# A change to a kernel

A Trainium2 kernel in Tile for eight cores. Each change is traced through the code before it is run; then its result is given, and at the end why.

## The inputs

From the reference program:

~~~python
D_MODEL = 1024
BATCH = 1
SEQ = 1024
DEPTH = 2
N_META = 16
GRID_W = 64
N_MIXERS = 3
RMS_EPS = 1e-6
NA_HEADS = 16
NA_HEAD_DIM = D_MODEL // NA_HEADS
WIN_H = 8
WIN_W = 16
COL_QBLOCK = WIN_W
COL_KBLOCK = 2 * WIN_W
GQA_Q_HEADS = 16
GQA_KV_HEADS = 4
GQA_HEAD_DIM = D_MODEL // GQA_Q_HEADS
Q_BLOCK = 128
ROPE_THETA = 10000.0
ML_HEADS = 4
ML_QK_DIM = D_MODEL // (2 * ML_HEADS)
ML_V_DIM = D_MODEL // ML_HEADS
ML_CHUNK = 64
FFN_RAW = -(-8 * D_MODEL // 3)
FFN_HIDDEN = -(-FFN_RAW // 256) * 256
kernel_name = 'hybrid_natten_gqa_mlstm_encoder'
_drawn_inputs = setup_float32
def setup_float32(seed: int = 0) -> dict:
    key = jax.random.key(0)
    ks = jax.random.split(key, 24)
    f32 = jnp.float32
    n_a = len(range(0, DEPTH, N_MIXERS))
    n_b = len(range(1, DEPTH, N_MIXERS))
    n_c = len(range(2, DEPTH, N_MIXERS))
    def w(k, shape, fan_in):
        return jax.random.normal(k, shape, f32) * (fan_in ** -0.5)
    def gain(k, shape):
        return 1.0 + 0.05 * jax.random.normal(k, shape, f32)
    gqa_cols = (GQA_Q_HEADS + 2 * GQA_KV_HEADS) * GQA_HEAD_DIM
    ml_cols = 2 * ML_HEADS * ML_QK_DIM + 2 * ML_HEADS * ML_V_DIM + 4 * ML_HEADS
    ib = 0.1 * jax.random.normal(ks[15], (n_c, 2, ML_HEADS), f32)
    fb = jnp.linspace(3.0, 6.0, ML_HEADS, dtype=f32) + 0.1 * jax.random.normal(ks[16], (n_c, 2, ML_HEADS), f32)
    c_gate_bias = jnp.stack([ib[:, 0], fb[:, 0], ib[:, 1], fb[:, 1]], axis=1)
    return {
        'x': jax.random.normal(ks[0], (BATCH, SEQ, D_MODEL), f32),
        'meta_tokens': jax.random.normal(ks[1], (N_META, D_MODEL), f32),
        'norm_mix': gain(ks[2], (DEPTH, D_MODEL)),
        'norm_ffn': gain(ks[3], (DEPTH, D_MODEL)),
        'norm_final': gain(ks[4], (D_MODEL,)),
        'a_w_qkv': w(ks[5], (n_a, D_MODEL, 3 * D_MODEL), D_MODEL),
        'a_rel_bias': 0.5 * jax.random.normal(ks[6], (n_a, NA_HEADS, 2 * WIN_H - 1, 2 * WIN_W - 1), f32),
        'a_meta_bias': 0.1 * jax.random.normal(ks[7], (n_a, NA_HEADS, N_META), f32),
        'a_w_o': w(ks[8], (n_a, D_MODEL, D_MODEL), D_MODEL),
        'b_w_qkv': w(ks[9], (n_b, D_MODEL, gqa_cols), D_MODEL),
        'b_q_norm': gain(ks[10], (n_b, GQA_HEAD_DIM)),
        'b_k_norm': gain(ks[11], (n_b, GQA_HEAD_DIM)),
        'b_w_o': w(ks[12], (n_b, D_MODEL, D_MODEL), D_MODEL),
        'c_w_in': w(ks[13], (n_c, D_MODEL, ml_cols), D_MODEL),
        'c_gate_bias': c_gate_bias,
        'c_out_norm': gain(ks[14], (n_c, ML_HEADS * ML_V_DIM)),
        'c_w_o': w(ks[17], (n_c, ML_HEADS * ML_V_DIM, D_MODEL), ML_HEADS * ML_V_DIM),
        'ffn_w1': w(ks[18], (DEPTH, D_MODEL, FFN_HIDDEN), D_MODEL),
        'ffn_w3': w(ks[19], (DEPTH, D_MODEL, FFN_HIDDEN), D_MODEL),
        'ffn_w2': w(ks[20], (DEPTH, FFN_HIDDEN, D_MODEL), FFN_HIDDEN),
    }
def setup_float32(seed=0):
    import zlib
    import numpy as np
    out = dict(_drawn_inputs(seed))
    spreads = {}
    factors = {'norm_mix': 3.271, 'a_meta_bias': 8.0, 'b_q_norm': 8.0, 'b_k_norm': 8.0}
    for name, (base, spread) in spreads.items():
        noise = np.random.default_rng([zlib.crc32(name.encode()), seed]).standard_normal(out[name].shape)
        drawn = base * np.exp(spread * noise) if base else spread * noise
        out[name] = __import__('jax').numpy.asarray(drawn.astype(out[name].dtype))
    for name, factor in factors.items():
        out[name] = (out[name] * factor).astype(out[name].dtype)
    return out
def setup_inputs():
    return {k: jnp.asarray(v).astype(jnp.bfloat16) for k, v in setup_float32(0).items()}
~~~

## The kernel

This version passes the check below. Parts that the changes do not touch are left out, as marked.

~~~python
import numpy as np
import ml_dtypes
import concourse.bass as bass
from concourse import mybir
from concourse.masks import make_identity
ALL = ("core_a", "core_b", "hbm")
BF, FH, F32 = mybir.dt.bfloat16, mybir.dt.float16, mybir.dt.float32
ACTF = mybir.ActivationFunctionType
ALU = mybir.AluOpType
AX = mybir.AxisListType
GROUPS = [list(range(8))]
EPS = 1e-6
NP = (64, 66)
# ... lines 14 to 16 left out
HT = (128, 128, 96)
# ... lines 18 to 26 left out
def _mask_table():
    out = np.zeros((128, 3, 736), np.float32)
    for v, (j, ks) in enumerate(((0, 0), (1, 8), (3, 32))):
        col = 0
        for half in range(2):
            nr, r0 = HALF_NR[half], HALF_R0[half]
            for g, i, xk in ((g, i, x) for g in range(4) for i in range(nr) for x in range(8)):
                    kr, kc = r0 + i, ks + 8 * g + xk
                    for p in range(128):
                        r, c = 8 * half + p // 16, 16 * j + p % 16
                        rs = min(max(r - 4, 0), 8)
                        qs = min(max(c - 8, 0), 48)
# ... lines 39 to 57 left out
def kernel(tc, ins, outs):
# ... lines 59 to 66 left out
    def after(later, earlier, info=SYNC):
# ... lines 68 to 75 left out
    ):
        nat_cm = tc.sbuf_pool(name="nat", bufs=1)
        nat = nat_cm.__enter__()
        def mm(dtype=F32, n=512):
            return pmm.tile([128, n], dtype, name="mm", tag="mm")
        def sa_(dtype=F32, n=512):
            return ps1.tile([128, n], dtype, name="s1", tag="s1")
        def sb_(dtype=F32, n=512):
            return ps2.tile([128, n], dtype, name="s2", tag="s2")
        turn = [0]
# ... lines 86 to 114 left out
        idb = per.tile([128, 128], BF, name="idb")
        nc.vector.tensor_copy(idb[:], idf[:])
        idh = per.tile([128, 128], FH, name="idh")
        nc.vector.tensor_copy(idh[:], idf[:])
        onesd = per.tile([128, 128], BF, name="onesd")
        nc.gpsimd.memset(onesd[:], 1.0 / 1024.0)
        epst = per.tile([128, 1], F32, name="epst")
# ... lines 122 to 125 left out
        hT = [per.tile([128, 8, n], F32, name=f"hT{p}") for p, n in enumerate(NP)]
        gT = per.tile([128, 40], F32, name="gT")
        xps = []
        for p in range(2):
            ps = pmm.tile([128, 512], BF, name="xps", tag="mm")
            for k in range(8):
                nc.tensor.transpose(ps[:, 64 * k:64 * k + 64], xt[p][:, k * 128:(k + 1) * 128], idb[0:64, 0:64])
            xps.append(ps)
        mps = ps1.tile([128, 64], BF, name="mps", tag="s1")
        nc.tensor.transpose(mps[:, 16:56], gn[:], idb[0:40, 0:40])
        for k in range(8):
            nc.tensor.transpose(mps[:, 2 * k:2 * k + 2], mt[0:2, k * 128:(k + 1) * 128], idb[0:2, 0:2])
        xv = [ps[:].rearrange("p (k t) -> p k t", k=8) for ps in xps]
        for ks in (slice(0, 4), slice(4, 8)):
            nc.vector.tensor_copy(hT[0][:, ks, :], xv[0][:, ks, :])
        nc.vector.tensor_copy(gT[:], mps[:, 16:56])
# ... lines 142 to 171 stand in the diff
            for _ in range(reps):
                nc.tensor.matmul(ps[:, 0:cols], lhsT=idb[:], rhs=rhs, start=True, stop=True)
# ... lines 174 to 187 stand in the diff
                                 start=k == 0, stop=k == 7)
            return ps[0:m, 0:4 * n].rearrange("d (r t) -> d r t", t=n)
        def residual(norm, g, terms):
            p, n = norm.p, norm.n
            ps = acc()
            for m in range(4):
                tl = terms(4 * g + m)
# ... lines 195 to 201 stand in the diff
            for _ in gen:
                pass
        def out_terms(w, ain):
            return lambda m: [(w[:, k, 128 * m:128 * m + 128], ain[:, k, :]) for k in range(8)]
# ... lines 206 to 219 stand in the diff
                return e
            def send(self, cc, sem, p, part):
                sl, mp = ((slice(0, 2), 128), (slice(2, 3), 96))[part]
                ga, gt = self.ga[p][0:mp, sl], self.gt[p][0:mp, sl]
                inc = cc.remote_dma_broadcast_einops(ga, gt, remote_sem=sem, rearrange="R p a S t -> S p a R t")
# ... lines 225 to 231 stand in the diff
                        load(e)
                    if t >= 1 and rh == 1:
# ... lines 234 to 251 stand in the diff
            r = residual(n1, 0, t1)
            next(r)
            n0.rstd()
            between(0, n0)
            run(r)
            run(residual(n1, 1, t1))
            n1.rstd()
            between(1, n1)
            behind()
        def gated(gate, out, in_):
            d = nc.sync.dma_start(out=out, in_=in_)
            if gate is not None:
                after(d, gate)
            return d
        def up_loads(i):
            w1 = per.tile([128, 8, 352], BF, name=f"w1_{i}", tag="w1")
            w3 = per.tile([128, 8, 352], BF, name=f"w3_{i}", tag="w3")
            return (w1, w3), [(w1[:], ins["ffn_w1"][i].rearrange("(k p) f -> p k f", p=128)),
                              (w3[:], ins["ffn_w3"][i].rearrange("(k p) f -> p k f", p=128))]
        def wo_loads(name, src):
            w = per.tile([128, 8, 1024], BF, name=name, tag="wo")
            sv = src[0].rearrange("(k p) f -> p k f", p=128)
            return w, [(w[:, k:k + 4], sv[:, k:k + 4]) for k in range(0, 8, 4)]
        def down_loads(i):
            w2 = per.tile([128, 3, 8, 1024], BF, name=f"w2_{i}", tag="w2")
            src = ins["ffn_w2"][i].rearrange("(r z) f -> z r f", z=352)
            return w2, [(w2[0:HT[t], t, r:r + 4], src[128 * t:128 * t + HT[t], r:r + 4]) for t in range(3) for r in (0, 4)]
        uall = new_uall()
        tflip = nat.tile([46, 63], BF, name="tflip")
        nc.gpsimd.tensor_scalar(tflip[:], tpad[:, ::-1], -1.0, 0.0, op0=ALU.mult, op1=ALU.add)
        nc.sync.dma_start(out=tpad_dram[:, :, :].rearrange("h r c -> (h r) c"), in_=tflip[:])
        with tc.collective(replica_groups=GROUPS, shared_outs=[uall[:]], sems=2) as cc:
            norms = [Norm(p, 0) for p in range(2)]
            for p in range(2):
                for g in range(2):
                    norms[p].squares(g)
                if p == 0:
                    norms[0].rstd()
# ... lines 290 to 296 stand in the diff
        td = tpad_dram[:, :, :]
        for a in range(8):
            src = bass.AP(td.tensor, (7 - a) * 63, [[1, 16], [1449, 2], [1, 993]])
            nc.sync.dma_start(out=mexp[16 * a:16 * a + 16, :, :], in_=src)
        msk = nat.tile([128, 3, 736], BF, name="msk")
        nc.sync.dma_start(out=msk[:], in_=mask_dram[:, :, :])
        nmb = nat.tile([128, 2, 16], BF, name="nmb")
        nc.gpsimd.tensor_scalar(nmb[:], mbb[:], -1.0, 0.0, op0=ALU.mult, op1=ALU.add)
        bia = nat.tile([128, 2, 4, 768], BF, name="bia")
        def bias_tile(eng, half, j, h):
# ... lines 307 to 313 left out
            dst = bia[:, h, j, off:off + nr * 32].rearrange("p (g a b) -> p g a b", g=4, b=8)
# ... lines 315 to 330 left out
        for p in range(2):
            for s in (2, 1, 0):
                for rh in range(2):
                    ps = project(uall, lambda k: wa[:, k, s, :], 128, p, rh)
                    c0, m0 = 512 * p + 256 * rh, 1024 + 8 * rh
# ... lines 336 to 339 left out
                    elif s == 0:
                        for h in range(2):
                            d = slice(64 * h, 64 * h + 64)
                            qv = qz[d, h, 512 * p:512 * p + 512].rearrange("d (j r c) -> d r j c", j=4, c=16)[:, 4 * rh:4 * rh + 4]
                            sv = ps[d, :, 0:64].rearrange("d r (j c) -> d r j c", c=16)
# ... lines 345 to 350 left out
                    else:
                        for half in range(2):
# ... lines 353 to 356 left out
                            q0, i0, cnt = rows[0][0], rows[0][1], len(rows)
                            dv = vT[half][:, :, i0:i0 + cnt, :].rearrange("d g r c -> d r g c")
                            sv = ps[:, q0:q0 + cnt, 0:64].rearrange("d r (g c) -> d r g c", c=8)
# ... lines 360 to 366 left out
        wo0, loads = wo_loads("wo_0", ins["a_w_o"])
# ... lines 368 to 370 left out
        w2, w2_loads = down_loads(0)
# ... lines 372 to 374 left out
        def v_chunks(half, jj):
            vf = vT[half][:].rearrange("d g r c -> d (g r c)")
            vps = sb_(FH, 1024)
            for j in (jj, jj + 1):
                base = KS[j] // 8 * HALF_NR[half] * 8
                for c, (c0, c1) in enumerate(chunks[half]):
                    o = (3 * (j - jj) + c) * 128
                    nc.tensor.transpose(vps[0:c1 - c0, o:o + 128], vf[:, base + c0:base + c1], idh[:])
                if half == 0:
                    o = (3 * (j - jj) + 2) * 128
                    nc.tensor.transpose(vps[96:112, o:o + 128], vTm[:], idh[:])
            vv = vps[:, 0:768].rearrange("p (j c d) -> p j c d", c=3, d=128)
            if half == 0:
                nc.vector.tensor_copy(vch[:, 0, jj:jj + 2, 0:2, :], vv[:, :, 0:2, :])
                nc.scalar.copy(vch[0:112, 0, jj:jj + 2, 2, :], vv[0:112, :, 2, :])
            else:
                nc.vector.tensor_copy(vch[:, 1, jj:jj + 2].rearrange("p j c d -> p (j c d)"), vps[:, 0:768])
        def v_meta():
            vps = sb_(FH, 1024)
# ... lines 394 to 409 stand in the diff
            if half == 2:
                nc.tensor.matmul(ps[0:16, 0:16], lhsT=qz[:, h, 1024:1040], rhs=kT[:, 1024:1040], start=True, stop=True)
                np_, n, bias = 16, 16, nmb[0:16, h, :]
            else:
                nr, r0 = HALF_NR[half], HALF_R0[half]
                np_, n = 128, nr * 32 + 16
                lq = qz[:, h, 512 * half + 128 * j:512 * half + 128 * j + 128]
                nc.tensor.matmul(ps[:, 0:nr * 32], lhsT=lq, rhs=kgrid[:, KS[j] // 8:KS[j] // 8 + 4, r0:r0 + nr, :], start=True, stop=True)
                nc.tensor.matmul(ps[:, nr * 32:n], lhsT=lq, rhs=kT[:, 1024:1040], start=True, stop=True)
                bias = bia[:, h, j, 368 * half:368 * half + n]
            z = nat.tile([128, 400], F32, name="z", bufs=3)
# ... lines 421 to 429 stand in the diff
            nc.vector.reciprocal(mx[0:np_, 3:4], mx[0:np_, 2:3])
            nc.gpsimd.tensor_scalar(pt[0:np_, 0:n], pt[0:np_, 0:n], mx[0:np_, 3:4], 0.0, op0=ALU.mult, op1=ALU.add)
        def key_chunks(half):
            return {0: ((0, 128), (128, 256), (256, 368)), 1: ((0, 128), (128, 256), (256, 384), (384, 400)), 2: ((0, 16),)}[half]
        def t_flip(i):
            half, j, h = tiles[i]
            pt, np_, n = pts.pop(i)
            pc = key_chunks(half)
            pps = sb_(FH, 1024)
            psb = nat.tile([128, 4, 128], FH, name="psb", bufs=3)
            psbs[i] = psb
            for c, (c0, c1) in enumerate(pc):
                nc.tensor.transpose(pps[0:c1 - c0, 128 * c:128 * c + np_], pt[0:np_, c0:c1], idh[0:np_, 0:np_])
            if half == 2:
                nc.vector.tensor_copy(psb[0:16, 0, 0:16], pps[0:16, 0:16])
                return
            lastn = pc[-1][1] - pc[-1][0]
            nf = len(pc) - 1
            nc.vector.tensor_copy(psb[:, 0:nf, :].rearrange("p a b -> p (a b)"), pps[:, 0:128 * nf])
            nc.scalar.copy(psb[0:lastn, nf, :], pps[0:lastn, 128 * nf:128 * nf + 128])
        def t_values(i):
# ... lines 451 to 457 left out
            nq = 16 if half == 2 else 128
# ... lines 459 to 462 left out
            if h == 1:
                if half == 2:
                    nc.scalar.copy(ao[1][:, :, 64:66], op[:, 0:16].rearrange("p (s t) -> p s t", t=2))
                else:
                    nc.scalar.copy(ao[half][:, :, 16 * j:16 * j + 16], op[:, 0:128].rearrange("p (s c) -> p s c", c=16))
        uall = new_uall()
        wb = per.tile([128, 8, 256], BF, name="wb")
        bsrc = ins["b_w_qkv"][0].rearrange("(k p) c -> p k c", p=128)
        kvh = pid // 2
        qkn = per.tile([2, 64], BF, name="qkn")
        w2_loads += [
# ... lines 474 to 477 left out
            (qkn[1:2, :], ins["b_k_norm"][:, :]),
        ]
        def ffn_load(e, k=2):
            for _ in range(k):
# ... lines 482 to 508 stand in the diff
                    send_heads(cc, cc.sems[0], ain[0], ao[0])
                if i in (14, 15):
                    run(residual(nm[0], i - 14, out_terms(wo0, ain[0])))
# ... lines 512 to 518 stand in the diff
                    gated(e, *w2_loads.pop(0))
            send_heads(cc, cc.sems[2], ain[1], ao[1])
            f = finish_mixer(cc, uall, up0, nm[1], wo0, ain[1])
        nat_cm.__exit__(None, None, None)
        gqa_cm = tc.sbuf_pool(name="gqa", bufs=1, reuse_waits="tile")
        gq_ = gqa_cm.__enter__()
        rope = gq_.tile([128, 2, 1040], F32, name="rope")
        w2_loads.append((rope[0:64], rope_dram[:, :, :]))
        ffn_rest(f, 3, ffn_load)
        assert not w2_loads
        wo1, loads = wo_loads("wo_1", ins["b_w_o"])
        up1, l2 = up_loads(1)
        late = loads + l2
        blk = gq_.tile([128, 128], BF, name="blk")
# ... lines 533 to 539 stand in the diff
        vaug = gq_.tile([128, 9, 128], FH, name="vaug")
        nc.gpsimd.memset(vaug[:, :, 64:128], 1.0)
        vT2 = gq_.tile([128, 1040], FH, name="vT2")
        qkT = sb_(BF, 512)
        nc.tensor.transpose(qkT[0:64, 0:2], qkn[0:2, :], idb[0:2, 0:2])
        gq = per.tile([128, 2], F32, name="gq")
        for half in range(2):
            d = slice(64 * half, 64 * half + 64)
            nc.vector.tensor_scalar(gq[d, 0:1], qkT[0:64, 0:1], 0.125, None, op0=ALU.mult)
            nc.vector.tensor_copy(gq[d, 1:2], qkT[0:64, 1:2])
        perm = gq_.tile([128, 128], FH, name="perm")
        pv, iv = (t[:].rearrange("p (g s c) -> p g s c", s=2, c=16) for t in (perm, idh))
        for b in range(2):
            nc.vector.tensor_copy(pv[:, :, b, :], iv[:, :, 1 - b, :])
        ropek = gq_.tile([64, 2, 1040], F32, name="ropek")
# ... lines 555 to 559 left out
        class Unit:
            def __init__(self, q, p, rh):
                self.q, self.p, self.rh, self.n = q, p, rh, NP[p]
                self.m = 128 if q else 64
                self.c0, self.w = 512 * p + 4 * rh * NP[p], 4 * NP[p]
            def project(self, uall):
                n, m, w = self.n, self.m, self.w
                cols = slice(0, 128) if self.q else slice(128, 256)
                self.ps = project(uall, lambda k: wb[:, k, cols], 128, self.p, self.rh).rearrange("d r t -> d (r t)")
                self.sq = wk.tile([128, 264], BF, name="rsq", bufs=2)
                self.gate = nc.scalar.activation(self.sq[0:m, 0:w], self.ps[0:m], ACTF.Square)
                tab = (rope if self.q else ropek)[0:m, :, self.c0:self.c0 + w]
                self.ab = gq_.tile([128, 2, 264], FH, name="rab", bufs=3)
                nc.vector.tensor_tensor(self.ab[0:m, :, 0:w], self.ps[0:m].unsqueeze(1).to_broadcast([m, 2, w]), tab, op=ALU.mult)
            def turn(self):
                m, w = self.m, self.w
                ss = sb_()
                nc.tensor.matmul(ss[0:m, 0:w], lhsT=blk[0:m, 0:m], rhs=self.sq[0:m, 0:w], start=True, stop=True)
                rl = gq_.tile([128, 264], F32, name="rrl", bufs=1)
                nc.scalar.activation(rl[0:m, 0:w], ss[0:m, 0:w], ACTF.Ln, bias=epst[0:m])
                self.rs = gq_.tile([128, 264], F32, name="rrs", bufs=2)
                nc.scalar.activation(self.rs[0:m, 0:w], rl[0:m, 0:w], ACTF.Exp, scale=-0.5)
                if not self.q:
                    nc.scalar.copy(vT2[64:128, self.c0:self.c0 + w], self.ps[64:128])
                self.rot = acc()
                nc.tensor.matmul(self.rot[0:m, 0:w], lhsT=idh[0:m, 0:m], rhs=self.ab[0:m, 0, 0:w], start=True, stop=False)
                nc.tensor.matmul(self.rot[0:m, 0:w], lhsT=perm[0:m, 0:m], rhs=self.ab[0:m, 1, 0:w], start=False, stop=True)
            def place(self):
                n, w = self.n, self.w
                if not self.q:
                    nc.vector.tensor_tensor(ka[0:64, self.c0:self.c0 + w], self.rot[0:64, 0:w], self.rs[0:64, 0:w], op=ALU.mult)
                    return
                rv, sv = (t[:, 0:w].rearrange("d (r t) -> d r t", t=n) for t in (self.rot, self.rs))
                for h in range(2):
# ... lines 594 to 694 stand in the diff
                warm(acc, 1)
            units[i - 1].turn()
            if i >= 2:
                units[i - 2].place()
            if i == 3:
                warm(acc, 6)
        units[4].place()
        units[5].turn()
        warm(acc, 2)
        vps = sb_(FH, 1024)
# ... lines 705 to 743 stand in the diff
        ffn_rest(f, 3)
        every = per.tile([64, 2, 2, 8, 512], BF, name="every", tag="uall")
# ... lines 746 to 765 stand in the diff
~~~

## The check

Each version is built for the chip and then run in the instruction-level simulator with its race detector on. The run must end, and the outputs must be finite and agree with the reference within bounds. A version can fail by a data race, a semaphore race, a deadlock, NaN or inf, wrong values, a read of memory that it has not written, or a refusal by the build. The simulator fills memory that was never written with NaN and refuses most reads of bytes that still belong to an earlier tile. Tile gives a tile its slot at its first write; tiles of one tag take their slots in the order in which the code first writes them, while other ready work may be reordered; a deadlock over slots is found when the kernel is built.

## Change 1, to the kernel above

~~~diff
--- before.py
+++ after.py
@@ -142,30 +142,51 @@
         nc.vector.tensor_copy(hT[1][:, :, 64:66], mps[:, 0:16].rearrange("p (k t) -> p k t", k=8))
         for ks in (slice(0, 4), slice(4, 8)):
             nc.vector.tensor_copy(hT[1][:, ks, 0:64], xv[1][:, ks, :])
+        def vol(shape, size, name):
+            t = wk.tile([128, size], FH, name=name, bufs=1)
+            n = int(np.prod(shape))
+            dims = " ".join("abc"[:len(shape)])
+            return t[:, 0:n].rearrange(f"p ({dims}) -> p {dims}", **dict(zip("abc", shape)))
         class Norm:
-            def __init__(self, p, gcol):
-                self.p, self.n, self.gcol = p, NP[p], gcol
-                self.sq = wk.tile([128, 8, self.n], BF, name=f"sq{p}", bufs=1)
-                self.hg = wk.tile([128, 8, self.n], F32, name=f"hg{p}", bufs=1)
+            def __init__(self, p, gcol, n=None):
+                self.p, self.n, self.gcol = p, n or NP[p], gcol
+                self.sq = wk.tile([128, 8, NP[p]], BF, name=f"sq{p}", bufs=1)[:, :, 0:self.n]
+                self.hg = wk.tile([128, 8, NP[p]], F32, name=f"hg{p}", bufs=1)[:, :, 0:self.n]
             def squares(self, g):
                 ks = slice(4 * g, 4 * g + 4)
-                nc.scalar.activation(self.sq[:, ks, :], hT[self.p][:, ks, :], ACTF.Square)
+                nc.scalar.activation(self.sq[:, ks, :], hT[self.p][:, ks, 0:self.n], ACTF.Square)
                 gv = gT[:, self.gcol + 4 * g:self.gcol + 4 * g + 4].unsqueeze(2).to_broadcast([128, 4, self.n])
-                nc.gpsimd.tensor_tensor(self.hg[:, ks, :], hT[self.p][:, ks, :], gv, op=ALU.mult)
+                nc.gpsimd.tensor_tensor(self.hg[:, ks, :], hT[self.p][:, ks, 0:self.n], gv, op=ALU.mult)
             def rstd(self):
                 n = self.n
                 ss = mm()
                 for k in range(8):
                     nc.tensor.matmul(ss[:, 0:n], lhsT=onesd[:], rhs=self.sq[:, k, :], start=k == 0, stop=k == 7)
-                lg = wk.tile([128, n], F32, name=f"lg{self.p}", bufs=1)
-                nc.scalar.activation(lg[:], ss[:, 0:n], ACTF.Ln, bias=epst[:])
-                nc.scalar.activation(ss[:, 128:128 + n], lg[:], ACTF.Exp, scale=-0.5)
+                lg = wk.tile([128, NP[self.p]], F32, name=f"lg{self.p}", bufs=1)[:, 0:n]
+                nc.scalar.activation(lg, ss[:, 0:n], ACTF.Ln, bias=epst[:])
+                nc.scalar.activation(ss[:, 128:128 + n], lg, ACTF.Exp, scale=-0.5)
                 self.rs = ss[:, 128:128 + n]
-            def result(self, dtype, name, cols=None):
-                w = cols or self.n
-                u = wk.tile([128, 8, w], dtype, name=f"{name}{self.p}", bufs=1)
-                self.last = nc.vector.tensor_tensor(u[:], self.hg[:, :, 0:w], self.rs[:, 0:w].unsqueeze(1).to_broadcast([128, 8, w]), op=ALU.mult)
+            def result(self):
+                u = vol([8, self.n], 8 * NP[self.p], f"u{self.p}")
+                self.last = nc.vector.tensor_tensor(u, self.hg, self.rs.unsqueeze(1).to_broadcast([128, 8, self.n]), op=ALU.mult)
                 return u
+        class FinalNorm(Norm):
+            def __init__(self, p, gcol, n):
+                super().__init__(p, gcol, n)
+                self.hgb = vol([8, n], 8 * NP[p], f"u{p}").bitcast(BF)
+            def squares(self, g):
+                ks = slice(4 * g, 4 * g + 4)
+                nc.scalar.activation(self.sq[:, ks, :], hT[self.p][:, ks, 0:self.n], ACTF.Square)
+                gv = gT[:, self.gcol + 4 * g:self.gcol + 4 * g + 4].unsqueeze(2).to_broadcast([128, 4, self.n])
+                nc.gpsimd.tensor_tensor(self.hgb[:, ks, :], hT[self.p][:, ks, 0:self.n], gv, op=ALU.mult)
+            def rstd(self):
+                ss = mm()
+                for k in range(8):
+                    nc.tensor.matmul(ss[0:64, 0:1], lhsT=self.sq[:, k, :], rhs=onesd[:, 0:1], start=k == 0, stop=k == 7)
+                lg = wk.tile([64, 2], F32, name=f"lgt{self.p}", bufs=1)
+                nc.scalar.activation(lg[:, 0:1], ss[0:64, 0:1], ACTF.Ln, bias=epst[0:64])
+                nc.scalar.activation(lg[:, 1:2], lg[:, 0:1], ACTF.Exp, scale=-0.5)
+                self.rt = lg[:, 1:2]
         def warm(tile_of, reps, cols=512):
             ps = tile_of()
             rhs = idb[:].unsqueeze(1).to_broadcast([128, cols // 128, 128])
@@ -174,14 +195,14 @@
         def new_uall():
             return per.tile([128, 2, 8, 8, 66], FH, name="uall", tag="uall")
         def send_u(cc, sem, uall, p, u):
-            dst = uall[:, p, :, :, 0:NP[p]]
-            inc = cc.remote_dma_broadcast_einops(dst, u[:], remote_sem=sem, repeat="R p k t -> S p R k t")
+            dst = uall[:, p, :, :, 0:u.shape[2]]
+            inc = cc.remote_dma_broadcast_einops(dst, u, remote_sem=sem, repeat="R p k t -> S p R k t")
             cc.wait_inc(sem, inc, acquire=[dst])
         def send_heads(cc, sem, ain, ao):
-            inc = cc.remote_dma_broadcast_einops(ain[:], ao[:], remote_sem=sem, rearrange="R p S t -> S p R t")
-            cc.wait_inc(sem, inc, acquire=[ain[:]])
-        def project(uall, lhs, m, p, rh):
-            n = NP[p]
+            inc = cc.remote_dma_broadcast_einops(ain, ao, remote_sem=sem, rearrange="R p S t -> S p R t")
+            cc.wait_inc(sem, inc, acquire=[ain])
+        def project(uall, lhs, m, p, rh, n=None):
+            n = n or NP[p]
             ps = acc()
             for k in range(8):
                 nc.tensor.matmul(ps[0:m, 0:4 * n], lhsT=lhs(k), rhs=uall[:, p, 4 * rh:4 * rh + 4, k, 0:n],
@@ -195,7 +216,7 @@
                 for i, (l, r) in enumerate(tl):
                     nc.tensor.matmul(ps[:, n * m:n * m + n], lhsT=l, rhs=r, start=i == 0, stop=i == len(tl) - 1)
                 yield
-            hv = hT[p][:, 4 * g:4 * g + 4, :]
+            hv = hT[p][:, 4 * g:4 * g + 4, 0:n]
             nc.vector.tensor_tensor(hv, ps[:, 0:4 * n].rearrange("p (m t) -> p m t", t=n), hv, op=ALU.add)
             norm.squares(g)
         def run(gen):
@@ -206,14 +227,13 @@
         def down_terms(w2, ga):
             return lambda m: [(w2[0:HT[t], t, r, 128 * m:128 * m + 128], ga[0:HT[t], t, r, :]) for t in range(3) for r in range(8)]
         class Ffn:
-            def __init__(self, uall, w1, w3):
-                self.uall, self.w1, self.w3 = uall, w1, w3
-                self.gt = [wk.tile([128, 3, 8, n], FH, name=f"gt{p}", bufs=1) for p, n in enumerate(NP)]
-                self.ga = [wk.tile([128, 3, 8, n], FH, name=f"ga{p}", bufs=1) for p, n in enumerate(NP)]
+            def __init__(self, uall, w1, w3, sizes):
+                self.uall, self.w1, self.w3, self.sizes = uall, w1, w3, sizes
+                self.gt, self.ga = ([vol([3, 8, n], 24 * NP[p], f"{g}{p}") for p, n in enumerate(sizes)] for g in ("gt", "ga"))
             def group(self, p, t, rh):
-                m, n = HT[t], NP[p]
-                a = project(self.uall, lambda k: self.w1[:, k, 128 * t:128 * t + m], m, p, rh)
-                b = project(self.uall, lambda k: self.w3[:, k, 128 * t:128 * t + m], m, p, rh)
+                m, n = HT[t], self.sizes[p]
+                a = project(self.uall, lambda k: self.w1[:, k, 128 * t:128 * t + m], m, p, rh, n)
+                b = project(self.uall, lambda k: self.w3[:, k, 128 * t:128 * t + m], m, p, rh, n)
                 s = wk.tile([128, 4, 66], F32, name="silu", bufs=2)
                 e = nc.scalar.activation(s[0:m, :, 0:n], a, ACTF.Silu)
                 nc.vector.tensor_tensor(self.gt[p][0:m, t, 4 * rh:4 * rh + 4, :], b, s[0:m, :, 0:n], op=ALU.mult)
@@ -225,7 +245,7 @@
                 cc.wait_inc(sem, inc, acquire=[ga])
         def ffn_rest(f, first, load=None):
             groups = [(p, t, rh) for p in range(2) for t in range(3) for rh in range(2)][first:]
-            with tc.collective(replica_groups=GROUPS, shared_outs=[g[:] for g in f.ga], sems=4) as cc:
+            with tc.collective(replica_groups=GROUPS, shared_outs=f.ga, sems=4) as cc:
                 for p, t, rh in groups:
                     e = f.group(p, t, rh)
                     if load:
@@ -234,18 +254,18 @@
                         f.send(cc, cc.sems[2 * p + t - 1], p, t - 1)
             nc.scalar.preload_act_table_set("natural_log_exp_and_others")
         def finish_mixer(cc, uall, up, norm, wo, ain1):
-            f = Ffn(uall, *up)
+            f = Ffn(uall, *up, (NP[0], norm.n))
             f.group(0, 0, 0)
+            f.group(0, 0, 1)
             for g in range(2):
                 run(residual(norm, g, out_terms(wo, ain1)))
-            f.group(0, 0, 1)
             nc.scalar.preload_act_table_set("natural_log_exp_and_others")
             norm.rstd()
             f.group(0, 1, 0)
-            send_u(cc, cc.sems[3], uall, 1, norm.result(FH, "u"))
+            send_u(cc, cc.sems[3], uall, 1, norm.result())
             return f
-        def down(f, w2, gcol, between, behind):
-            n0, n1 = Norm(0, gcol), Norm(1, gcol)
+        def down(f, w2, gcol, between, behind, kind=Norm):
+            n0, n1 = (kind(p, gcol, f.sizes[p]) for p in range(2))
             t0, t1 = down_terms(w2, f.ga[0]), down_terms(w2, f.ga[1])
             run(residual(n0, 0, t0))
             run(residual(n0, 1, t0))
@@ -290,7 +310,7 @@
             norms[1].rstd()
             warm(sb_, 9)
             for p in range(2):
-                u = norms[p].result(FH, "u")
+                u = norms[p].result()
                 send_u(cc, cc.sems[p], uall, p, u)
         after(load_wa(0), norms[0].last)
         mexp = nat.tile([128, 2, 993], BF, name="mexp")
@@ -394,16 +414,16 @@
             nc.tensor.transpose(vps[0:16, 0:128], vTm[:], idh[:])
             nc.scalar.copy(vm[:], vps[0:16, 0:128])
         kgrid = kT[:, 0:1024].rearrange("d (r g c) -> d g r c", g=8, c=8)
-        def new_ao(p):
-            return wk.tile([128, 8, NP[p]], FH, name=f"ao{p}", bufs=1)
-        def new_ain(p):
-            return wk.tile([128, 8, NP[p]], FH, name=f"ain{p}", bufs=1)
+        def new_ao(p, n=None):
+            return vol([8, n or NP[p]], 8 * NP[p], f"ao{p}")
+        def new_ain(p, n=None):
+            return vol([8, n or NP[p]], 8 * NP[p], f"ain{p}")
         ao = [new_ao(p) for p in range(2)]
         ain = [new_ain(p) for p in range(2)]
         tiles = [(0, j, h) for j in range(4) for h in range(2)] + [(1, j, h) for j in range(4) for h in range(2)]
         tiles.insert(9, (2, 0, 0))
         tiles.insert(12, (2, 0, 1))
-        ops, pts, mxs_, psbs = {}, {}, {}, {}
+        ops, pts, mxs_, psbs, zs = {}, {}, {}, {}, {}
         def t_scores(i):
             half, j, h = tiles[i]
             ps = sa_()
@@ -421,9 +441,11 @@
             mx = nat.tile([128, 4], F32, name="mx", bufs=6)
             pt = nat.tile([128, 400], FH, name="pt", bufs=6)
             nc.vector.tensor_tensor_reduce(z[0:np_, 0:n], ps[0:np_, 0:n], bias, 1.0, 3.0e38, ALU.add, ALU.min, mx[0:np_, 0:1])
-            e = nc.scalar.activation(pt[0:np_, 0:n], z[0:np_, 0:n], ACTF.Exp, bias=mx[0:np_, 0:1], scale=-1.0, accum_out=mx[0:np_, 2:3])
-            pts[i], mxs_[i] = (pt, np_, n), mx
-            return e
+            pts[i], mxs_[i], zs[i] = (pt, np_, n), mx, z
+        def t_exp(i):
+            pt, np_, n = pts[i]
+            mx = mxs_[i]
+            return nc.scalar.activation(pt[0:np_, 0:n], zs.pop(i)[0:np_, 0:n], ACTF.Exp, bias=mx[0:np_, 0:1], scale=-1.0, accum_out=mx[0:np_, 2:3])
         def t_scale(i):
             pt, np_, n = pts[i]
             mx = mxs_.pop(i)
@@ -482,27 +504,25 @@
                 if w2_loads:
                     o, s_ = w2_loads.pop(0)
                     gated(e, o, s_)
-        with tc.collective(replica_groups=GROUPS, shared_outs=[ain[0][:], ain[1][:], uall[:]], sems=4) as cc:
+        with tc.collective(replica_groups=GROUPS, shared_outs=[ain[0], ain[1], uall[:]], sems=4) as cc:
             nm = [Norm(p, 16) for p in range(2)]
-            v_chunks(0, 0)
-            v_chunks(0, 2)
             T = len(tiles)
             for i in range(T + 4):
                 if i < T:
-                    e = t_scores(i)
-                    if i in (0, 2):
-                        o, s_ = w2_loads.pop(0)
-                        gated(e, o, s_)
-                if i < T:
-                    warm(mm, 1, 512 if i < 4 else 256)
+                    t_scores(i)
+                    warm(mm, 1, 256)
                 if 1 <= i <= T:
                     t_scale(i - 1)
-                if i in (1, 2):
-                    v_chunks(1, 2 * i - 2)
+                if 0 <= i - 3 < T:
+                    t_flip(i - 3)
+                if i < T:
+                    e = t_exp(i)
+                    if i in (0, 2):
+                        gated(e, *w2_loads.pop(0))
+                if i < 4:
+                    v_chunks(i // 2, i % 2 * 2)
                 if i == 3:
                     v_meta()
-                if 0 <= i - 3 < T:
-                    t_flip(i - 3)
                 if i >= 4:
                     t_values(i - 4)
                 if i == 11:
@@ -512,7 +532,7 @@
                 if i == 16:
                     nm[0].rstd()
                 if i == 17:
-                    send_u(cc, cc.sems[1], uall, 0, nm[0].result(FH, "u"))
+                    send_u(cc, cc.sems[1], uall, 0, nm[0].result())
                 if i >= T:
                     warm(sa_, 1)
                 if i in (13, 14):
@@ -533,7 +553,7 @@
         nc.gpsimd.memset(blk[:], 0.0)
         nc.gpsimd.memset(blk[0:64, 0:64], 1.0 / 64.0)
         nc.gpsimd.memset(blk[64:128, 64:128], 1.0 / 64.0)
-        qa = gq_.tile([128, 2080], FH, name="qa")
+        qa = gq_.tile([128, 2048], FH, name="qa")
         ka = gq_.tile([128, 1040], FH, name="ka")
         nc.gpsimd.memset(qa[64:128, :], 0.0)
         nc.gpsimd.memset(ka[64:128, :], 1.0)
@@ -594,101 +614,70 @@
                     d = slice(64 * h, 64 * h + 64)
                     g0 = 1024 * h + 512 * self.p + 256 * self.rh
                     nc.vector.tensor_tensor(qa[0:64, g0:g0 + 256].rearrange("d (r c) -> d r c", c=64), rv[d, :, 0:64], sv[d, :, 0:64], op=ALU.mult)
-                    if self.p == 1:
-                        m0 = 2048 + 16 * h + 8 * self.rh
-                        nc.vector.tensor_tensor(qa[0:64, m0:m0 + 8].rearrange("d (r c) -> d r c", c=2), rv[d, :, 64:66], sv[d, :, 64:66], op=ALU.mult)
         units = [Unit(q, p, rh) for p in range(2) for q in (False, True) for rh in range(2)]
         uall = new_uall()
         with tc.collective(replica_groups=GROUPS, shared_outs=[uall[:]], sems=2) as cc:
             def hand(p, norm):
-                send_u(cc, cc.sems[p], uall, p, norm.result(FH, "u"))
+                send_u(cc, cc.sems[p], uall, p, norm.result())
             def first_units():
                 units[0].project(uall)
             down(f, w2, 8, hand, first_units)
         w2, w2_loads = down_loads(1)
-        ao = [new_ao(p) for p in range(2)]
-        ain = [new_ain(p) for p in range(2)]
-        mxs = gq_.tile([128, 17, 4], F32, name="mxs")
-        hl = gq_.tile([128, 17, 2], FH, name="hl")
-        CHUNKS = {"A": (0, 256), "B": (256, 256), "C": (1024, 512), "D": (512, 512), "E": (1536, 512), "M": (2048, 32)}
-        def piece(qt, b):
-            pn = 128 if qt < 16 else 32
+        ao = [new_ao(p, 64) for p in range(2)]
+        ain = [new_ain(p, 64) for p in range(2)]
+        mxs = gq_.tile([128, 16, 4], F32, name="mxs")
+        hl = gq_.tile([128, 16, 2], FH, name="hl")
+        CHUNKS = {"A": (0, 256), "B": (256, 256), "C": (1024, 512), "D": (512, 512), "E": (1536, 512)}
+        def scores(qt, b):
             s1 = sa_()
-            nc.tensor.matmul(s1[0:pn, :], lhsT=qa[:, 128 * qt:128 * qt + pn], rhs=ka[:, 512 * b:512 * b + 512], start=True, stop=True)
-            nc.vector.tensor_reduce(mxs[0:pn, qt, b:b + 1], s1[0:pn, :], axis=AX.X, op=ALU.max)
-        def qtiles(c):
+            nc.tensor.matmul(s1[:], lhsT=qa[:, 128 * qt:128 * qt + 128], rhs=ka[:, 512 * b:512 * b + 512], start=True, stop=True)
+            return s1
+        def half_max(qt, b):
+            s1 = scores(qt, b)
+            nc.vector.tensor_reduce(mxs[:, qt, b:b + 1], s1[:], axis=AX.X, op=ALU.max)
+        def finish_max(c):
             q0, w = CHUNKS[c]
-            return q0 // 128, max(w // 128, 1), min(w, 128)
-        def pieces(c):
-            t0, nq, _ = qtiles(c)
-            return [lambda i=i, b=b: piece(t0 + i, b) for i in range(nq) for b in range(2)]
-        def finish_max(c):
-            t0, nq, pn = qtiles(c)
+            t0, nq = q0 // 128, w // 128
             sm = mm()
             for i in range(nq):
-                nc.tensor.matmul(sm[0:pn, 16 * i:16 * i + 16], lhsT=qa[:, 128 * (t0 + i):128 * (t0 + i) + pn], rhs=ka[:, 1024:1040], start=True, stop=True)
+                nc.tensor.matmul(sm[:, 16 * i:16 * i + 16], lhsT=qa[:, 128 * (t0 + i):128 * (t0 + i) + 128], rhs=ka[:, 1024:1040], start=True, stop=True)
             qs = slice(t0, t0 + nq)
-            nc.vector.tensor_reduce(mxs[0:pn, qs, 2], sm[0:pn, 0:16 * nq].rearrange("p (a b) -> p a b", b=16), axis=AX.X, op=ALU.max)
-            nc.vector.tensor_reduce(mxs[0:pn, qs, 3], mxs[0:pn, qs, 0:3], axis=AX.X, op=ALU.max)
-            nc.vector.tensor_copy(hl[0:pn, qs, 0], mxs[0:pn, qs, 3])
-            nc.vector.tensor_tensor(hl[0:pn, qs, 1], mxs[0:pn, qs, 3], hl[0:pn, qs, 0], op=ALU.subtract)
+            nc.vector.tensor_reduce(mxs[:, qs, 2], sm[:, 0:16 * nq].rearrange("p (a b) -> p a b", b=16), axis=AX.X, op=ALU.max)
+            nc.vector.tensor_reduce(mxs[:, qs, 3], mxs[:, qs, 0:3], axis=AX.X, op=ALU.max)
+            nc.vector.tensor_copy(hl[:, qs, 0], mxs[:, qs, 3])
+            nc.vector.tensor_tensor(hl[:, qs, 1], mxs[:, qs, 3], hl[:, qs, 0], op=ALU.subtract)
         def spread_max(c):
-            t0, nq, pn = qtiles(c)
             q0, w = CHUNKS[c]
             mr = mm()
-            for i in range(nq):
-                nc.tensor.matmul(mr[64:66, 128 * i:128 * i + pn], lhsT=hl[0:pn, t0 + i, :], rhs=idh[0:pn, 0:pn], start=True, stop=True)
+            for i in range(w // 128):
+                nc.tensor.matmul(mr[64:66, 128 * i:128 * i + 128], lhsT=hl[:, q0 // 128 + i, :], rhs=idh[:], start=True, stop=True)
             nc.scalar.mul(qa[64:66, q0:q0 + w], mr[64:66, 0:w], -1.0)
         def divide(c, op):
             q0, w = CHUNKS[c]
-            rd = gq_.tile([64, 512], F32, name="rd", bufs=2)
+            rd = gq_.tile([64, 512], F32, name="rd")
             nc.scalar.activation(rd[:, 0:w], op[64:128, 0:w], ACTF.Ln)
             nc.scalar.activation(rd[:, 0:w], rd[:, 0:w], ACTF.Exp, scale=-1.0)
-            if c == "M":
-                for h in range(2):
-                    nc.vector.tensor_tensor(ao[1][64 * h:64 * h + 64, :, 64:66], op[0:64, 16 * h:16 * h + 16].rearrange("p (s t) -> p s t", t=2),
-                                            rd[:, 16 * h:16 * h + 16].rearrange("p (s t) -> p s t", t=2), op=ALU.mult)
-                return
             h, p, s0 = q0 // 1024, q0 % 1024 // 512, q0 % 512 // 64
             nc.vector.tensor_tensor(ao[p][64 * h:64 * h + 64, s0:s0 + w // 64, 0:64], op[0:64, 0:w].rearrange("p (s t) -> p s t", t=64),
                                     rd[:, 0:w].rearrange("p (s t) -> p s t", t=64), op=ALU.mult)
-        def values(op, pT, kt, w):
+        live = {}
+        def weigh(c, kt):
+            q0, w = CHUNKS[c]
             kn = 128 if kt < 8 else 16
-            nc.tensor.matmul(op[:, 0:w], lhsT=vaug[0:kn, kt, :], rhs=pT[0:kn, kt, 0:w], start=kt == 0, stop=kt == 8)
-        def attend(c, side):
+            if kt == 0:
+                live[c] = gq_.tile([128, 9, 512], FH, name="pT", bufs=2)
+            s2 = sb_()
+            nc.tensor.matmul(s2[0:kn, 0:w], lhsT=ka[:, 128 * kt:128 * kt + kn], rhs=qa[:, q0:q0 + w], start=True, stop=True)
+            return nc.scalar.activation(live[c][0:kn, kt, 0:w], s2[0:kn, 0:w], ACTF.Exp)
+        def values(c, kt):
             q0, w = CHUNKS[c]
-            op = mm()
-            pT = gq_.tile([128, 9, 512], FH, name="pT", bufs=2)
-            for kt in range(9):
-                kn = 128 if kt < 8 else 16
-                s2 = sb_()
-                nc.tensor.matmul(s2[0:kn, 0:w], lhsT=ka[:, 128 * kt:128 * kt + kn], rhs=qa[:, q0:q0 + w], start=True, stop=True)
-                e = nc.scalar.activation(pT[0:kn, kt, 0:w], s2[0:kn, 0:w], ACTF.Exp)
-                for fn in side.get(kt, ()):
-                    fn()
-                if kt in side.get("loads", ()) and w2_loads:
-                    gated(e, *w2_loads.pop(0))
-                if kt >= 2:
-                    values(op, pT, kt - 2, w)
-            values(op, pT, 7, w)
-            values(op, pT, 8, w)
-            divide(c, op)
-        def attend_meta():
-            q0, w = CHUNKS["M"]
-            op = mm()
-            pT = gq_.tile([128, 9, 32], FH, name="pTm")
-            s2 = sb_()
-            for kt in range(9):
-                kn = 128 if kt < 8 else 16
-                nc.tensor.matmul(s2[0:kn, w * kt:w * kt + w], lhsT=ka[:, 128 * kt:128 * kt + kn], rhs=qa[:, q0:q0 + w], start=True, stop=True)
-            nc.scalar.activation(pT[:, 0:8, :], s2[:, 0:8 * w].rearrange("p (a b) -> p a b", b=w), ACTF.Exp)
-            nc.scalar.activation(pT[0:16, 8, :], s2[0:16, 8 * w:9 * w], ACTF.Exp)
-            return op, pT
-        def end_meta(st):
-            op, pT = st
-            for kt in range(9):
-                values(op, pT, kt, 32)
-            divide("M", op)
+            kn = 128 if kt < 8 else 16
+            if kt == 0:
+                live[c, "op"] = mm()
+            op = live[c, "op"]
+            nc.tensor.matmul(op[:, 0:w], lhsT=vaug[0:kn, kt, :], rhs=live[c][0:kn, kt, 0:w], start=kt == 0, stop=kt == 8)
+            if kt == 8:
+                divide(c, op)
         for i in range(1, 6):
             units[i].project(uall)
             if i < 4:
@@ -705,39 +694,64 @@
         for kt in range(9):
             kn = 128 if kt < 8 else 16
             nc.tensor.transpose(vps[0:kn, 64 * kt:64 * kt + 64], vT2[64:128, 128 * kt:128 * kt + kn], idh[64:128, 64:128])
-        nc.scalar.copy(vaug[:, 0:8, 0:64], vps[:, 0:512].rearrange("p (g d) -> p g d", d=64))
-        nc.scalar.copy(vaug[0:16, 8, 0:64], vps[0:16, 512:576])
         units[5].place()
         for o, s_ in late:
             gated(units[5].gate, o, s_)
-        for fn in pieces("A"):
-            fn()
-            warm(mm, 1)
+        queue = [(qt, b) for qt in (0, 1, 2, 3, 8, 9, 10, 11, 4, 5, 6, 7, 12, 13, 14, 15) for b in range(2)]
+        def step(n=1):
+            for _ in range(n):
+                half_max(*queue.pop(0))
+        step(2)
+        warm(mm, 1)
+        nc.scalar.copy(vaug[:, 0:8, 0:64], vps[:, 0:512].rearrange("p (g d) -> p g d", d=64))
+        step(1)
+        warm(mm, 2)
+        nc.scalar.copy(vaug[0:16, 8, 0:64], vps[0:16, 512:576])
+        step(1)
+        warm(mm, 2)
         finish_max("A")
-        pB, pC, pD, pE, pM = (pieces(c) for c in "BCDEM")
-        pB[0]()
-        warm(mm, 1)
-        pB[1]()
+        step(2)
         spread_max("A")
         uall2 = new_uall()
-        with tc.collective(replica_groups=GROUPS, shared_outs=[ain[0][:], ain[1][:], uall2[:]], sems=4) as cc:
-            nm = [Norm(p, 24) for p in range(2)]
+        with tc.collective(replica_groups=GROUPS, shared_outs=[ain[0], ain[1], uall2[:]], sems=4) as cc:
+            nm = [Norm(p, 24, 64) for p in range(2)]
             u6, u7 = units[6], units[7]
-            attend("A", {0: [pB[2]], 1: [pB[3]], 2: [lambda: u6.project(uall)], 3: [lambda: finish_max("B")], 4: [u6.turn],
-                         5: [lambda: spread_max("B"), pC[0]], 6: [u6.place], 7: [pC[1]], 8: [lambda: u7.project(uall)]})
-            attend("B", {0: [pC[2]], 1: [u7.turn, pC[3]], 2: [pC[4]], 3: [u7.place], 4: [pC[5]], 5: [pC[6]], 6: [pC[7]],
-                         7: [lambda: finish_max("C")], 8: [pD[0], lambda: spread_max("C")]})
-            attend("C", {0: [pD[1]], 1: [pD[2]], 2: [pD[3]], 3: [pD[4]], 4: [pD[5]], 5: [pD[6]], 6: [pD[7]],
-                         7: [lambda: finish_max("D")], 8: [pE[0], lambda: spread_max("D")], "loads": (0, 4)})
-            send_heads(cc, cc.sems[0], ain[0], ao[0])
             ot = out_terms(wo1, ain[0])
-            meta = []
-            attend("D", {0: [pE[1]], 1: [pE[2]], 2: [pE[3]], 3: [pE[4]], 4: [pE[5]], 5: [pE[6], lambda: run(residual(nm[0], 0, ot))],
-                         6: [pE[7]], 7: [lambda: finish_max("E"), lambda: run(residual(nm[0], 1, ot))],
-                         8: [pM[0], lambda: spread_max("E")], "loads": (0, 6)})
-            attend("E", {0: [pM[1], nm[0].rstd], 1: [lambda: send_u(cc, cc.sems[1], uall2, 0, nm[0].result(FH, "u"))],
-                         2: [lambda: finish_max("M")], 3: [lambda: spread_max("M")], 5: [lambda: meta.append(attend_meta())],
-                         7: [lambda: end_meta(meta[0])], "loads": (3, 6)})
+            jobs = {
+                ("A", 3): [lambda: finish_max("B")],
+                ("A", 5): [lambda: spread_max("B")],
+                ("B", 1): [lambda: u6.project(uall)],
+                ("B", 3): [u6.turn],
+                ("B", 6): [u6.place],
+                ("B", 7): [lambda: finish_max("C")],
+                ("B", 8): [lambda: spread_max("C")],
+                ("C", 0): [lambda: u7.project(uall)],
+                ("C", 2): [u7.turn],
+                ("C", 4): [u7.place],
+                ("C", 7): [lambda: finish_max("D")],
+                ("C", 8): [lambda: spread_max("D")],
+                ("D", 1): [lambda: send_heads(cc, cc.sems[0], ain[0], ao[0])],
+                ("D", 6): [lambda: run(residual(nm[0], 0, ot))],
+                ("D", 7): [lambda: finish_max("E")],
+                ("D", 8): [lambda: run(residual(nm[0], 1, ot)), lambda: spread_max("E")],
+                ("E", 1): [nm[0].rstd],
+                ("E", 2): [lambda: send_u(cc, cc.sems[1], uall2, 0, nm[0].result())],
+            }
+            maxes = {"A": (0, 1, 2, 4, 6, 8), "B": (0, 2, 4, 5), "C": (0, 1, 2, 3, 4, 5, 6, 6), "D": (0, 1, 2, 3, 4, 5, 5, 6)}
+            for c, kts in maxes.items():
+                for kt in kts:
+                    jobs.setdefault((c, kt), []).insert(0, step)
+            steps = [(c, kt) for c in "ABCDE" for kt in range(9)]
+            loads_at = {("C", 0), ("C", 4), ("D", 0), ("D", 7), ("E", 3), ("E", 6)}
+            for i in range(len(steps) + 2):
+                if i < len(steps):
+                    e = weigh(*steps[i])
+                    if steps[i] in loads_at:
+                        gated(e, *w2_loads.pop(0))
+                if i >= 2:
+                    values(*steps[i - 2])
+                for fn in jobs.get(steps[i], ()) if i < len(steps) else ():
+                    fn()
             send_heads(cc, cc.sems[2], ain[1], ao[1])
             f = finish_mixer(cc, uall2, up1, nm[1], wo1, ain[1])
         gqa_cm.__exit__(None, None, None)
@@ -746,20 +760,19 @@
         ov = outs[0][0].rearrange("(q r p) f -> q p r f", q=2, p=64)
         with tc.collective(replica_groups=GROUPS, shared_outs=[every[:]], sems=4) as cc:
             def final(p, norm):
-                n = 64
                 for c in range(2):
-                    ks = slice(4 * c, 4 * c + 4)
-                    y = wk.tile([128, 4, n], BF, name=f"y{c}", bufs=2)
-                    nc.vector.tensor_tensor(y[:], norm.hg[:, ks, 0:n], norm.rs[:, 0:n].unsqueeze(1).to_broadcast([128, 4, n]), op=ALU.mult)
                     yps = sb_(BF, 1024)
                     for k in range(4):
-                        nc.tensor.transpose(yps[0:64, 128 * k:128 * k + 128], y[:, k, :], idb[:])
+                        nc.tensor.transpose(yps[0:64, 128 * k:128 * k + 128], norm.hgb[:, 4 * c + k, :], idb[:])
                     ysb = wk.tile([64, 512], BF, name=f"ysb{c}", bufs=2)
-                    nc.scalar.copy(ysb[:], yps[0:64, 0:512])
+                    if c == 0:
+                        nc.scalar.mul(ysb[:], yps[0:64, 0:512], norm.rt)
+                    else:
+                        nc.vector.tensor_scalar(ysb[:], yps[0:64, 0:512], norm.rt, None, op0=ALU.mult)
                     dst = every[:, p, c]
                     inc = cc.remote_dma_broadcast_einops(dst, ysb[:], remote_sem=cc.sems[2 * p + c], repeat="R p f -> S p R f")
                     cc.wait_inc(cc.sems[2 * p + c], inc, acquire=[dst])
-            down(f, w2, 32, final, lambda: None)
+            down(f, w2, 32, final, lambda: None, FinalNorm)
         for p in range(2):
             for c in range(2):
                 nc.sync.dma_start(out=ov[p][:, :, 512 * c:512 * c + 512], in_=every[:, p, c])
~~~

### Trace

1. The diff, in order.
- `vol` makes FH tiles in `wk` (`u`, `ao`, `ain`, `gt`, `ga`), flat sized by NP and viewed at the real n.
- `Norm` takes an optional n and slices `sq`, `hg`, `lg`. `result()` writes `u{p}`.
- `FinalNorm` puts the gained rows in a bf16 view of `u{p}` and a per-token rstd in `lgt{p}`.
- `send_u`, `send_heads`, `project`, `residual` and `Ffn` follow n or take views.
- `finish_mixer` moves `f.group(0, 0, 1)` ahead of the residual.
- Layer 0 attention splits `t_exp` from `t_scores` and moves `t_flip` and `v_chunks`.
- Layer 1 drops meta queries: `qa` 2080 to 2048, `mxs` and `hl` 17 to 16, chunk M gone.
- `attend` becomes `weigh`, `values` and a `jobs` table. The maxes come from one `queue` popped by `step`.
- `final` transposes `hgb` and scales by `norm.rt`.

2. `vol` sizes. For `u1` the tile is 8*66 = 528 elements; with n = 64 the view is 512 and starts at 0. `ga1` is 24*66 = 1584, view 24*64 = 1536. Tags keep one size, so slots do not change. Callers now pass views: `send_u` uses `u`, `send_heads` uses `ao`, and `shared_outs=f.ga` is a list of views. `self.ga[p][0:mp, sl]` indexes a four-dimension view. These are consistent.

3. Does layer 1 read tokens 64:66 that nobody sends? `nm = [Norm(p, 24, 64)]` leads to `f = Ffn(uall, *up, (NP[0], norm.n))`, sizes (64, 64). `group` passes n = 64 to `project`, and `send_u` fills `0:u.shape[2]` = 0:64. `down` builds norms with `f.sizes[p]` = 64, so `residual` touches only `0:n`. Layer 0 passes n = 66 from `nm[1]`. Keys for meta still come from the units through NP. Readers match writers.

4. `FinalNorm`. `hgb` is written by GpSimd in SBUF, both g halves, before `final` transposes `4 * c + k`. The rstd matmul has lhsT [128, 64] and rhs [128, 1], giving `ss[0:64, 0:1]`, eight accumulating steps. Ln and Exp fill `lgt` columns 0 and 1, and `norm.rt` is [64, 1] beside [64, 512] data. The bf16 transposes write four aligned 128-element runs, and ScalarE or VectorE read them from PSUM. The Trainium skill allows narrow reads there and a [P, 1] operand. `self.hg` is made but never written or read here. The earlier `u{p}` tile is read only by its send, written earlier in code. This closes.

5. Layer 0 order. At i = 0..3, `v_chunks(i // 2, i % 2 * 2)` gives (0,0), (0,2), (1,0), (1,2); `v_meta` comes at 3 and the first `t_values(0)` at i = 4. At i = 3, `t_scale(2)` runs after `t_exp(2)`, and `t_flip(0)` follows `t_scale(0)` from i = 1. `zs.pop(i)` is in the same trip that wrote it, inside three z buffers. At i = 21, `t_flip(18)` is skipped since T = 18. This closes.

6. Is `ao[0]` complete at its send? Steps have nine per chunk: C8 is index 26, D1 index 28. At index 28 `values(*steps[26])` runs `values("C", 8)` and so `divide("C")`, before the jobs of D1 send. A, B and C cover h0 s0:8 and h1 for p = 0. D and E finish `ao[1]`, and `values("E", 8)` is at index 46, before the second send. `loads_at` has six entries and `down_loads(1)` yields six. `uall` is last read by `u7.project` at C0, ahead of the `uall2` send at E2. These close.

7. Which columns of `qa` does each pop of `queue` read? A pop `half_max(qt, b)` reads all 128 rows of `qa[:, 128*qt:128*qt+128]`. Before the collective: step(2), step(1), step(1), step(2), six pops: qt 0, 1, 2, both halves. `finish_max("A")` needs qt 0 and 1, already done. Chunk A has six pops: 3, 8, 9. `finish_max("B")` at A3 comes after (3,1) at A1. Chunk B has four pops: 10 and 11, done by B5, with `finish_max("C")` at B7. So 16 pops precede C.

8. Chunk C, by `"C": (0, 1, 2, 3, 4, 5, 6, 6)`: C0 (4,0), C1 (4,1), C2 (5,0), C3 (5,1), C4 (6,0), C5 (6,1), C6 (7,0) and (7,1). The columns are 512:640 for qt 4, 640:768 for qt 5, 768:896 for qt 6 and 896:1024 for qt 7.

9. Who writes those? `g0 = 1024 * h + 512 * self.p + 256 * self.rh`. Unit 6 is (q, p 1, rh 0): g0 = 512, covering 512:768. Unit 7 is (q, p 1, rh 1): g0 = 768, covering 768:1024. `("B", 6): [u6.place]` precedes C0, so qt 4 and 5 are safe. `("C", 4): [u7.place]` shares its key with the pop of (6,0).

10. Which goes first at C4? `jobs.setdefault((c, kt), []).insert(0, step)` puts `step` at index 0, so the list is `[step, u7.place]` and the loop calls them in that order. `half_max(6, 0)` therefore issues a matmul with `lhsT=qa[:, 768:896]` before any line has written rows 0:64 of those columns. The only printed initialisation is `nc.gpsimd.memset(qa[64:128, :], 0.0)`, rows 64 to 127. Lines 555 to 559 are left out and are not guessed at.

11. Could Tile reorder this safely? Dependencies follow code order: the later write by `u7.place` becomes a write after the read, so it is held behind the matmul. Every schedule reads first. `qa` lies in the `gqa` pool, entered after `nat` was exited, so the bytes are either an earlier tile's or NaN fill. A wrong row maximum would only shift a softmax, but the read itself is refused.

12. Remaining places: D pops 12 to 15 follow `u7.place`, with `finish_max("E")` at D7 after the last pop at D6, and 6+6+4+8+8 = 32 empties the queue. `u6.turn` and `u7.turn` each follow their projects.

13. Weighing: the only fault is the C4 read of `qa[0:64, 768:896]`, fixed by program order and met on every schedule, in every core. The forecast is a refused read of memory not yet written for this tile, ahead of any NaN check on the outputs.

Verdict before the run: it reads memory that it has not written, or goes out of bounds (chance of passing: 4 in 100).

### Result

The version read memory that it had not written, or went out of bounds.

~~~text
concourse.bass_interp.WorkerFailure: Worker process crashed during simulation: 1 (exit code 1), 2 (exit code 1), 3 (exit code 1), 4 (exit code 1), 5 (exit code 1), 6 (exit code 1), 7 (exit code 1), 8 (exit code 1)
Worker 1 raised RuntimeError: Attempt to read data for sbuf tensor qa_1383 (id: 152) accessed memory that's potentially conflicting with
- qz_147 (line 123, id: 16)
(The other workers' errors are in this exception's `raised`, and on stderr.)
~~~

## Trying a fix

Steps 8 to 10 found it: the `step` inserted before `u7.place` at ("C", 4) pops (6, 0) and reads `qa[0:64, 768:896]` too early. The message's `qa_1383` is that tile, and `qz_147` is the earlier tile that still owns the bytes. Recounting the other pops shows no second one ahead of its `place`.

~~~diff
--- before.py
+++ after.py
@@ -728,5 +728,5 @@
                 ("C", 0): [lambda: u7.project(uall)],
                 ("C", 2): [u7.turn],
-                ("C", 4): [u7.place],
+                ("C", 3): [u7.place],
                 ("C", 7): [lambda: finish_max("D")],
                 ("C", 8): [lambda: spread_max("D")],
~~~

At C3 the list becomes `[step, u7.place]`: the pop is (5, 1), over columns that unit 6 placed at B6, and unit 7 then fills 768:1024 before C4 pops (6, 0). `u7.turn` at C2 still comes first, so `rot` and `rs` exist, and both are held for a shorter stretch. No tile or count changes. The remaining risk is a fault in the last collective or in `FinalNorm`, which the first run did not reach. Chance of passing: 86 in 100.

The patched version passed the check.

The pass confirms that placing unit 7 before the (6, 0) pop removes the refused read, and that nothing after it fails in the simulator; the patched version was not run on a chip. It cures the fault: the write now precedes the read in code order. It gives up one loop step between `u7.turn` and `u7.place`, with every pop kept. Appending `step` in the `maxes` loop, instead of `insert(0, step)`, would also put the placement first at C4; that was not run.

## Why change 1 failed

The deciding rule comes from the check: most reads of bytes that still belong to an earlier tile are refused, and this matmul's read of `qa` is one of them. Tile orders accesses by the code, so it cannot move a later write ahead of such a read. Before the change, `u7.place` stood at step 3 of `attend("B", ...)`, and the first piece of chunk D came at step 8.

A chip has no such refusal. Stale bytes would enter the row maximum that shifts the exponentials; how far the output moves is not run.

The trace in hindsight. The forecast was right, and by the right cause. Steps 7 to 10 decided it, and they hold. Step 10 left open whether lines 555 to 559 write those rows; the message settles that some bytes of `qa` that were read still belonged to another tile, and the pass after moving `u7.place` alone shows that they were bytes that unit 7 writes. Step 11 left open NaN fill or an earlier tile; the message names an earlier tile. Its remark that a wrong maximum "would only shift a softmax" is too strong: a maximum far too high can take every exponential of a row to zero, and one far too low can overflow `pT`, which is FH. Step 13 says "in every core": all eight workers crashed, but only one error is printed. The pass of the patched version supports the closings of steps 2 to 6 and 12 in the simulator.

To carry over. When side work is moved into a job table keyed by loop step, list the order inside each key and check that every pop of a shared queue reads only columns whose producer comes earlier, above all where `insert(0, ...)` puts the reader ahead of the producer under one key.
